# A change to a kernel

A Trainium2 kernel in Tile. Each change is traced through the code before it is run; then its result is given, and at the end why.

## The inputs

From the reference program:

~~~python
D_MODEL = 1024
BATCH = 1
SEQ = 1024
DEPTH = 1
N_ATT_HEADS = 4
ATT_DK = 64
ATT_DV = 2 * ATT_DK
ATT_QK_W = N_ATT_HEADS * 2 * ATT_DK
ATT_V_W = N_ATT_HEADS * ATT_DV
Q_BLOCK = 128
CHUNK = 128
SGU_GROUPS = 4
SGU_GROUP_DIM = 128
SGU_W = SGU_GROUPS * SGU_GROUP_DIM
IN_W = 2 * ATT_QK_W + ATT_V_W + 2 * SGU_W
BRANCH_W = ATT_V_W + SGU_W
N_EXPERTS = 16
CAP_FACTOR = 2
D_FF_EXPERT = 2048
EPS = 1e-6
kernel_name = "hybrid_diffattn_sgu_ec_moe_encoder"
_drawn_inputs = setup_inputs
def setup_inputs(seed: int = 0) -> dict:
    key = jax.random.key(seed)
    ks = jax.random.split(key, 24)
    f32 = jnp.float32
    L, D = DEPTH, D_MODEL
    nrm = lambda k, shape, scale: jax.random.normal(k, shape, f32) * scale
    return {
        "x": jax.random.normal(ks[0], (BATCH, SEQ, D), f32),
        "norm_mix_g": 1.0 + nrm(ks[1], (L, D), 0.02),
        "w_in": nrm(ks[2], (L, D, IN_W), D ** -0.5),
        "w_gate": nrm(ks[3], (L, D, 2 * D), D ** -0.5),
        "b_gate": nrm(ks[4], (L, 2 * D), 0.02),
        "lam_q1": nrm(ks[5], (L, ATT_DK), 0.1),
        "lam_k1": nrm(ks[6], (L, ATT_DK), 0.1),
        "lam_q2": nrm(ks[7], (L, ATT_DK), 0.1),
        "lam_k2": nrm(ks[8], (L, ATT_DK), 0.1),
        "subln_g": 1.0 + nrm(ks[9], (L, ATT_DV), 0.02),
        "sgu_ln_g": 1.0 + nrm(ks[10], (L, SGU_W), 0.02),
        "sgu_ln_b": nrm(ks[11], (L, SGU_W), 0.02),
        "sgu_w": nrm(ks[12], (L, SGU_GROUPS, CHUNK, CHUNK), CHUNK ** -0.5),
        "sgu_b": 1.0 + nrm(ks[13], (L, SGU_GROUPS, CHUNK), 0.02),
        "w_branch": nrm(ks[14], (L, BRANCH_W, D), (BRANCH_W // 2) ** -0.5),
        "w_out": nrm(ks[15], (L, D, D), D ** -0.5),
        "norm_ffn_g": 1.0 + nrm(ks[16], (L, D), 0.02),
        "w_router": nrm(ks[17], (L, D, N_EXPERTS), D ** -0.5),
        "w_e_gate": nrm(ks[18], (L, N_EXPERTS, D, D_FF_EXPERT), D ** -0.5),
        "w_e_up": nrm(ks[19], (L, N_EXPERTS, D, D_FF_EXPERT), D ** -0.5),
        "w_e_down": nrm(ks[20], (L, N_EXPERTS, D_FF_EXPERT, D), D_FF_EXPERT ** -0.5),
        "final_norm_g": 1.0 + nrm(ks[21], (D,), 0.02),
    }
def setup_inputs(seed=0):
    import zlib
    import numpy as np
    out = dict(_drawn_inputs(seed))
    spreads = {}
    factors = {'b_gate': 8.0,
     'lam_q1': 8.0,
     'lam_k2': 3.091,
     'subln_g': 5.011,
     'sgu_ln_g': 6.726,
     'sgu_ln_b': 7.367,
     'sgu_b': 7.644,
     'norm_ffn_g': 4.49,
     'final_norm_g': 2.749}
    for name, (base, spread) in spreads.items():
        noise = np.random.default_rng([zlib.crc32(name.encode()), seed]).standard_normal(out[name].shape)
        drawn = base * np.exp(spread * noise) if base else spread * noise
        out[name] = __import__('jax').numpy.asarray(drawn.astype(out[name].dtype))
    for name, factor in factors.items():
        out[name] = (out[name] * factor).astype(out[name].dtype)
    return out
~~~

## The kernel

This version passes the check below. Parts that the changes do not touch are left out, as marked.

~~~python
import math
from contextlib import ExitStack
import concourse.bass as bass
import concourse.tile as tile
from concourse import mybir
from concourse._compat import with_exitstack
F32 = mybir.dt.float32
F32R = mybir.dt.float32r
BF = mybir.dt.bfloat16
I32 = mybir.dt.int32
AF = mybir.ActivationFunctionType
OP = mybir.AluOpType
AX = mybir.AxisListType
S, D = 1024, 1024
H = 4
E, CAP = 16, 128
EPS = 1e-6
LAMBDA_INIT = 0.2
NSLOT = 32
NEXTRA = 16
POOLC = 768
GSA = (2,) * 10 + (3,) * 3 + (4,) * 3
MSA, ROOM, ROOM0, PF0, PF1, SA0 = 3, 36, 43, 9, 15, 1
WOS = (0, 0, 0, 0, 0, 1, 2, 3)
FY = 4
BGN, BG7, T1, T2, T3 = 4, 3, 2, 2, 4
LAG = 2
FILL = (5, 2, 1, 1) + (1, 0, 1, 0) * 7 + (1, 1, 1, 1, 1)
PU, PS_, PG, PV, PQK, PBS, PBA, PO = 0, 4, 8, 24, 28, 36, 40, 44
NPRE = 52
def slope(h):
    return 2.0 ** (-8.0 * (h + 1) / H)
def f32(ap):
    return ap.bitcast(F32)
@with_exitstack
def block_kernel(ctx, tc, x, wpre, wexp, cols, rows, sguw, out):
    nc = tc.nc
    ctx.enter_context(tc.manual_schedule())
    cst = ctx.enter_context(tc.tile_pool(name="cst", bufs=1))
    big = ctx.enter_context(tc.tile_pool(name="big", bufs=1))
    sml = ctx.enter_context(tc.tile_pool(name="sml", bufs=2))
    pre = ExitStack()
    prp = pre.enter_context(tc.tile_pool(name="prp", bufs=1))
    ext = ExitStack()
    extra = {"pool": ext.enter_context(tc.tile_pool(name="ext0", bufs=1))}
    psp = ctx.enter_context(tc.tile_pool(name="psp", bufs=1, space=bass.MemoryType.PSUM))
    drm = ctx.enter_context(tc.tile_pool(name="drm", bufs=1, space=bass.MemoryType.DRAM))
    def slot(shape, dt, name):
        return big.tile(shape, dt, name=name, tag="s", bufs=NSLOT)
    def slot2(shape, dt, name):
        return extra["pool"].tile(shape, dt, name=name, tag="s2", bufs=NEXTRA)
    def slot3(shape, dt, name):
        return extra["mid"].tile(shape, dt, name=name, tag="s3", bufs=8)
    def pbig(name, shape=(128, 1024)):
        return psp.tile(list(shape), F32, name=name, tag="P", bufs=3)
    def psml(name, shape=(128, 512)):
        return psp.tile(list(shape), F32, name=name, tag="t", bufs=2)
    mm = nc.tensor.matmul
    raw, hi, lo = {}, {}, {}
    state = {"load": 0, "split": 0, "live2": 0}
    where = {0: False, 1: False}
    NPIECE = NPRE + E * 48
    order, place = [], {}
    for j in range(E * 4 + 1):
        if j < E * 4:
            place["gu", j] = NPRE + len(order)
            order += [j * 12 + k for k in range(8)]
        if j > 0:
            place["down", j - 1] = NPRE + len(order)
            order += [(j - 1) * 12 + 8 + k for k in range(4)]
    def load(i):
        in2 = i >= NPRE and state["live2"] < NEXTRA
        state["live2"] += in2
        where[i] = in2
        t = (slot2 if in2 else slot3 if PBS < i < PBA else slot)([128, 1024], F32, "raw")
        src = wpre[i] if i < NPRE else wexp[order[i - NPRE]]
        nc.sync.dma_start(t, src)
        raw[i] = t
    def split(i):
        new = slot3 if PBS < i < PBA else slot
        h = new([128, 1024], F32R, "whi")
        l = new([128, 1024], F32R, "wlo")
        r = raw.pop(i)
        nc.scalar.activation(h, r, AF.Copy)
        nc.vector.tensor_sub(l, r, f32(h))
        hi[i], lo[i] = h, l
        state["live2"] -= where.pop(i)
    def advance(i, sa, ra, end=NPIECE):
        while state["load"] <= min(i + ra, end - 1):
            load(state["load"])
            state["load"] += 1
        while state["split"] <= min(i + sa, end - 1):
            split(state["split"])
            state["split"] += 1
    def stream(i, sa, room):
        while state["split"] <= min(i + sa, NPIECE - 1):
            if state["load"] == state["split"]:
                load(state["load"])
                state["load"] += 1
            split(state["split"])
            state["split"] += 1
        while state["load"] < NPIECE and state["load"] - state["split"] + 2 * (state["split"] - i) < room:
            load(state["load"])
            state["load"] += 1
    def take(i):
        return hi.pop(i), lo.pop(i)
    colt = cst.tile([128, 41 + 128], F32, name="colt")
    nc.gpsimd.dma_start(colt, cols)
    g_mix, b_gate, g_sub, g_ffn = colt[:, 0:8], colt[:, 8:24], colt[:, 24:25], colt[:, 25:33]
    g_fin = colt[:, 161:169]
    w_r = colt[:, 33:161].rearrange("p (k e) -> p k e", k=8)
    ramp = prp.tile([128, 128], F32, name="ramp")
    nc.gpsimd.iota(ramp, pattern=[[1, 128]], base=0, channel_multiplier=-1,
                   allow_small_or_imprecise_dtypes=True)
    ident = cst.tile([128, 128], F32, name="ident")
    nc.vector.tensor_scalar(ident, ramp, 0.0, None, op0=OP.is_equal)
    tri = cst.tile([128, 128], BF, name="tri")
    nc.vector.tensor_scalar(tri, ramp, 0.0, None, op0=OP.is_ge)
    ones_b = cst.tile([128, 128], BF, name="ones_b")
    nc.vector.memset(ones_b, 1.0)
    ones_f = cst.tile([128, 1], F32, name="ones_f")
    nc.vector.memset(ones_f, 1.0)
    slots_f = cst.tile([128, 128], F32, name="slots_f")
    nc.gpsimd.iota(slots_f, pattern=[[1, 128]], base=1, channel_multiplier=0,
                   allow_small_or_imprecise_dtypes=True)
    tabs = prp.tile([128, 1920], F32, name="tabs")
    nc.gpsimd.iota(tabs, pattern=[[1, 1920]], base=-896, channel_multiplier=-1,
                   allow_small_or_imprecise_dtypes=True)
    stat = cst.tile([128, 8, 8], F32, name="stat")
    acc_d = drm.tile([S, D], F32, name="acc_d")
    h2_d = drm.tile([S, D], F32, name="h2_d")
    gate_d = drm.tile([16, 128, 1024], F32, name="gate_d")
    stk_d = drm.tile([12, 128, 1024], F32R, name="stk_d")
    def bcast_row(t, lo_, n):
        nc.gpsimd.dma_start(t, bass.AP(tensor=rows.tensor, offset=rows.offset + lo_, ap=[[0, 128], [1, n]]))
    def rstd_of(dst, ssq, n, eng=None):
        nc.vector.tensor_scalar(dst, ssq, 1.0 / n, EPS, op0=OP.mult, op1=OP.add)
        nc.vector.reciprocal(dst, dst)
        nc.scalar.activation(dst, dst, AF.Sqrt)
    xt = []
    for t in range(8):
        v = slot([128, 1024], F32, "x")
        nc.sync.dma_start(v, x[t * 128:(t + 1) * 128, :])
        xt.append(v)
        if t == 3:
            load(0)
            load(1)
            state["load"] = 2
    hT = [(slot2([128, 1024], F32R, "hTh"), slot2([128, 1024], F32R, "hTl")) for _ in range(8)]
    def norm_x(n):
        for t in range(4 * n, 4 * n + 4):
            j = slot([128, 1024], F32, "junk")
            nc.scalar.activation(j, xt[t], AF.Square, accum_out=stat[:, 0, t:t + 1])
            rstd_of(stat[:, 1, t:t + 1], stat[:, 0, t:t + 1], D)
            nc.vector.tensor_scalar(xt[t], xt[t], stat[:, 1, t:t + 1], None, op0=OP.mult)
    def turn_x(n, k):
        p = psml("pT")
        for j in range(4):
            nc.tensor.transpose(p[:, j * 128:(j + 1) * 128], xt[4 * n + j][:, k * 128:(k + 1) * 128], ident)
        h_, l_ = hT[k][0][:, n * 512:(n + 1) * 512], hT[k][1][:, n * 512:(n + 1) * 512]
        nc.scalar.activation(h_, p, AF.Copy, scale=g_mix[:, k:k + 1])
        nc.vector.scalar_tensor_tensor(l_, p, g_mix[:, k:k + 1], f32(h_), op0=OP.mult, op1=OP.subtract)
    def gemm_k(p, w, n, k):
        ks, ns = slice(k * 128, (k + 1) * 128), slice(n * 512, (n + 1) * 512)
        (wh, wl), (rhh, rhl) = w, hT[k]
        mm(p[:, ns], wh[:, ks], rhh[:, ns], start=(k == 0), stop=False)
        mm(p[:, ns], wh[:, ks], rhl[:, ns], start=False, stop=False)
        mm(p[:, ns], wl[:, ks], rhh[:, ns], start=False, stop=(k == 7))
    def gemm_t(p, w):
        (wh, wl) = w
        for k in range(8):
            ks = slice(k * 128, (k + 1) * 128)
            rhh, rhl = hT[k]
            for a, b, first, last in ((wh, rhh, k == 0, False), (wh, rhl, False, False),
                                      (wl, rhh, False, k == 7)):
                for n in range(2):
                    mm(p[:, n * 512:(n + 1) * 512], a[:, ks], b[:, n * 512:(n + 1) * 512], start=first, stop=last)
    def gemm_n(p, lhs, ws):
        for k in range(8):
            lh, ll = lhs(k)
            wh, wl = ws[k // 2]
            wh, wl = wh[:, (k % 2) * 512:(k % 2 + 1) * 512], wl[:, (k % 2) * 512:(k % 2 + 1) * 512]
            mm(p, lh, wh, start=(k == 0), stop=False)
            mm(p, lh, wl, start=False, stop=False)
            mm(p, ll, wh, start=False, stop=(k == 7))
    norm_x(0)
    advance(PU, 0, 1)
    uT = []
    def u_out(p):
        u = slot([128, 1024], F32, "uT")
        nc.scalar.activation(u, p, AF.Gelu)
        uT.append(u)
    pu0, pu1 = pbig("pu"), pbig("pu")
    w0 = take(PU)
    for k in range(8):
        turn_x(0, k)
# ... lines 197 to 200 left out
    gemm_k(pu0, w0, 0, 7)
    w1 = take(PU + 1)
    norm_x(1)
    for k in range(8):
# ... lines 205 to 217 left out
    swt = slot([128, 4, 128], F32, "swt")
    nc.gpsimd.dma_start(swt, sguw)
    xt = w0 = w1 = None
    for b in range(2, 4):
        advance(PU + b, b - 1, b + 2)
        p = pbig("pu")
        gemm_t(p, take(PU + b))
        if b == 2:
            u_out(pu0)
# ... lines 227 to 229 left out
    def col_tok(t):
        return lambda k: (hT[k][0][:, t * 128:(t + 1) * 128], hT[k][1][:, t * 128:(t + 1) * 128])
    advance(PS_, 3, 5)
    ws = [take(PS_ + j) for j in range(4)]
    sn = []
    for t in range(8):
        p = psml("psn") if t % 2 else pbig("psn", (128, 512))
        v = slot([128, 512], F32, "sn")
        gemm_n(p, col_tok(t), ws)
        nc.scalar.activation(v, p, AF.Gelu, accum_out=stat[:, 2, t:t + 1])
        nc.vector.tensor_scalar(stat[:, 3, t:t + 1], stat[:, 2, t:t + 1], -1.0 / 512, None, op0=OP.mult)
        nc.vector.tensor_scalar(v, v, stat[:, 3, t:t + 1], None, op0=OP.add)
        jk = slot([128, 512], F32, "junk")
        nc.scalar.activation(jk, v, AF.Square, accum_out=stat[:, 4, t:t + 1])
        sn.append(v)
        if t >= 4:
            advance(PG, min(t - 4, 2), 4)
    ws = None
    rstd_of(stat[:, 5, :], stat[:, 4, :], 512)
    def norm_s(t):
        nc.vector.scalar_tensor_tensor(sn[t], sn[t], stat[:, 5, t:t + 1], lng[:, 0], op0=OP.mult, op1=OP.mult)
        nc.vector.tensor_add(sn[t], sn[t], lng[:, 1])
    lam = cst.tile([128, 4], F32, name="lam")
    lj = prp.tile([128, 64], F32, name="lj")
    for j in range(2):
        o = 512 + 128 * j
        nc.vector.scalar_tensor_tensor(lj, sgub[:, o:o + 64], 1.0, sgub[:, o + 64:o + 128], op0=OP.mult,
                                       op1=OP.mult, accum_out=lam[:, j:j + 1])
    def gate_block(b):
        advance(PG + b, GSA[b], GSA[b] + 3)
        p = pbig("pg")
        gemm_t(p, take(PG + b))
        g = slot([128, 1024], F32, "gst")
        nc.scalar.activation(g, p, AF.Sigmoid, bias=b_gate[:, b:b + 1])
        nc.gpsimd.dma_start(gate_d[b], g)
    bT = uT
    def spatial(g):
        p = pbig("pz")
        for c in range(8):
            mm(p[:, c * 128:(c + 1) * 128], sn[c][:, g * 128:(g + 1) * 128], swt[:, g, :], start=True, stop=True)
        z = slot([128, 8, 128], F32, "z")
        nc.vector.tensor_tensor(z, p.rearrange("p (c t) -> p c t", c=8),
                                sgub[:, None, g * 128:(g + 1) * 128].to_broadcast([128, 8, 128]), op=OP.add)
        nc.vector.tensor_mul(uT[g], uT[g], z.rearrange("p c t -> p (c t)"))
    for b in range(16):
# ... lines 275 to 278 left out
        if b == 2:
            nc.scalar.activation(tabs, tabs, AF.Abs)
            nc.scalar.activation(tabs, tabs, AF.Copy, scale=-1.0)
        if 2 <= b < 6:
            spatial(b - 2)
    sn = None
    nc.scalar.activation(lam[:, 0:2], lam[:, 0:2], AF.Exp)
    nc.vector.tensor_sub(lam[:, 2:3], lam[:, 1:2], lam[:, 0:1])
    nc.vector.tensor_scalar(lam[:, 2:3], lam[:, 2:3], -LAMBDA_INIT, None, op0=OP.add)
    advance(PV, 3, 6)
    ws = [take(PV + j) for j in range(4)]
    vv = [(slot([128, 8, 128], F32R, "vh"), slot([128, 8, 128], F32R, "vl")) for _ in range(H)]
    for tp in range(4):
        if tp:
            advance(PQK - 1, 1 if tp < 3 else 2, 4, PBS)
        p = pbig("pv")
        for j in range(2):
            gemm_n(p[:, j * 512:(j + 1) * 512], col_tok(2 * tp + j), ws)
        pr = p.rearrange("p (a h d) -> p a h d", a=2, h=H)
        for h, (vh, vl) in enumerate(vv):
            nc.scalar.activation(vh[:, 2 * tp:2 * tp + 2], pr[:, :, h], AF.Copy)
            nc.vector.tensor_sub(vl[:, 2 * tp:2 * tp + 2], pr[:, :, h], f32(vh[:, 2 * tp:2 * tp + 2]))
    ws = None
    bhl = []
    def split_b(g):
        bh, bl = slot([128, 1024], F32R, "bh"), slot([128, 1024], F32R, "bl")
        nc.scalar.activation(bh, bT[g], AF.Copy)
        nc.vector.tensor_sub(bl, bT[g], f32(bh))
        bT[g] = None
        bhl.append((bh, bl))
    stk = {}
    for pos, h in enumerate(reversed(range(H))):
        st = [slot([128, 1024], F32R, f"st{j}") for j in range(4)]
        for j, sc in enumerate((0.125 / slope(h), 1.0)):
            advance(PQK + 2 * pos + j, 1, 3, PBS + 1)
            p = pbig("pqk")
            gemm_t(p, take(PQK + 2 * pos + j))
            hi_, lo_ = st[2 * j], st[2 * j + 1]
            nc.scalar.activation(hi_, p, AF.Copy, scale=sc)
            nc.vector.scalar_tensor_tensor(lo_, p, sc, f32(hi_), op0=OP.mult, op1=OP.subtract)
# ... lines 319 to 328 left out
    attp = extra["mid"] = att.enter_context(tc.tile_pool(name="attp", bufs=1))
    oT = []
    steps = [(h, qt) for h in range(H) for qt in range(8)]
    PR, AA, AT, ZZ = {}, {}, {}, {}
    ssq = cst.tile([128, 32], F32, name="ssq")
    zall = cst.tile([128, 2, 32], F32, name="zall")
# ... lines 335 to 348 left out
    def biasmax(i, c):
        h, qt = steps[i]
        if c == 0:
            ZZ[i] = sml.tile([128, 8], F32, name="zz", bufs=4)
        s = slot([128, 1024], F32, "sc")
        nc.vector.tensor_tensor_reduce(s, PR[i][c], tabs[:, 896 - qt * 128:1920 - qt * 128], -slope(h), 3.0e38,
                                       op0=OP.add, op1=OP.min, accum_out=ZZ[i][:, c:c + 1])
        PR[i][c] = s
    def expo(i, c):
        s = PR[i][c]
        nc.scalar.activation(s, s, AF.Exp, bias=ZZ[i][:, c:c + 1], scale=-1.0, accum_out=zall[:, c, i:i + 1])
    def factor(i):
        zz = ZZ[i]
        nc.vector.reciprocal(zz[:, 2:3], zall[:, 1, i:i + 1])
        nc.vector.scalar_tensor_tensor(zz[:, 3:4], zz[:, 2:3], zall[:, 0, i:i + 1], lam[:, 2:3], op0=OP.mult,
                                       op1=OP.mult)
    def weight(i):
        zz = ZZ.pop(i)
        p0, p1 = PR.pop(i)
        a, b = slice(0, POOLC), slice(POOLC, 1024)
        nc.gpsimd.tensor_tensor(p1[:, a], p1[:, a], zz[:, 3:4].to_broadcast([128, POOLC]), op=OP.mult)
        nc.gpsimd.tensor_tensor(p0[:, a], p0[:, a], p1[:, a], op=OP.add)
        nc.vector.scalar_tensor_tensor(p0[:, b], p1[:, b], zz[:, 3:4], p0[:, b], op0=OP.mult, op1=OP.add)
        AA[i] = p0
    def turn(i):
        a = AA[i]
        p = pbig("pA", (128, 8, 128))
        for k in range(8):
            nc.tensor.transpose(p[:, k, :], a[:, k * 128:(k + 1) * 128], ident)
        AA[i] = p
    def a_hi(i):
        qt = steps[i][1]
        if qt % 2 == 0:
            AT[0] = attp.tile([128, 8, 256], F32R, name="aTh", bufs=2)
            AT[1] = attp.tile([128, 8, 256], F32R, name="aTl", bufs=2)
        q2 = (qt % 2) * 128
        nc.scalar.activation(AT[0][:, :, q2:q2 + 128], AA[i], AF.Copy)
    def a_lo(i):
        h, qt = steps[i]
        q2 = (qt % 2) * 128
        nc.vector.tensor_sub(AT[1][:, :, q2:q2 + 128], AA.pop(i), f32(AT[0][:, :, q2:q2 + 128]))
        if qt % 2 == 1:
            for part in range(2):
                todo.append((h, qt // 2, AT[0], AT[1], part))
    todo = []
    OA = {}
# ... lines 395 to 412 left out
    def gate_in(b):
        g = (slot3 if mids[0] else slot)([128, 1024], F32, "gin")
        nc.sync.dma_start(g, gate_d[b])
        return g
    late = []
    mids = [True]
    def flush():
        while late:
            f, *args = late.pop(0)
            f(*args)
    def finish(m, ns, p, dt):
        nc.vector.tensor_mul(m[:, ns], m[:, ns], p)
        if ns.stop == 1024:
            (nc.sync if dt < 6 else nc.gpsimd).dma_start(gate_d[8 + dt], m)
# ... lines 427 to 445 left out
    g_sub8 = cst.tile([128, 1], F32, name="g_sub8")
    nc.vector.tensor_scalar(g_sub8, g_sub, 1.0 - LAMBDA_INIT, None, op0=OP.mult)
    zinv = cst.tile([128, 32], F32, name="zinv")
    ahl = []
    def squares(h):
        sq = slot([128, 1024], F32, "sq")
        nc.scalar.activation(sq, oT[h], AF.Square)
        return sq
    def sumsq(hs, sqs):
        p = pbig("pq", (128, 32))
        for h, sq in zip(hs, sqs):
            for j in range(8):
                mm(p[:, h * 8 + j:h * 8 + j + 1], sq[:, j * 128:(j + 1) * 128], ones_f, start=True,
                   stop=True)
        c = slice(8 * hs[0], 8 * hs[-1] + 8)
        nc.vector.reciprocal(zinv[:, c], zall[:, 0, c])
        nc.vector.tensor_tensor(ssq[:, c], p[:, c], zinv[:, c], op=OP.mult)
        nc.vector.tensor_mul(ssq[:, c], ssq[:, c], zinv[:, c])
        rstd_of(ssq[:, c], ssq[:, c], 128)
        nc.vector.tensor_mul(ssq[:, c], ssq[:, c], zinv[:, c])
# ... lines 466 to 482 left out
    SQ = {}
# ... lines 484 to 498 left out
        for _ in range(FILL[i + 1] if i >= 0 else 0):
# ... lines 500 to 521 left out
    for _ in range(4):
# ... lines 523 to 525 left out
    for _ in fill:
# ... lines 527 to 533 left out
    extra["pool"] = moe.enter_context(tc.tile_pool(name="ext1", bufs=1))
    srp = moe.enter_context(tc.tile_pool(name="srp", bufs=1))
    mT = [(slot2([128, 8, 128], F32R, "mh"), slot2([128, 8, 128], F32R, "ml")) for _ in range(8)]
    state["live2"] = 16
    def branch_a(p, w, dt, ks):
        for k in ks:
            o = (dt % 2) * 512 + k * 128
            for c, (x_, y_) in enumerate(((0, 0), (0, 1), (1, 0))):
                for n in range(2):
                    ns = slice(n * 512, n * 512 + 512)
                    mm(p[:, ns], w[x_][:, o:o + 128], ahl[k][y_][:, ns], start=(k == 0 and c == 0),
                       stop=(k == 3 and c == 2))
    P, W, G = {}, {}, {}
    def mix(d):
        ga, gb = G[d]
        nc.vector.tensor_mul(ga, ga, P.pop(d))
        (nc.gpsimd if d < 6 else nc.vector).tensor_tensor(ga, ga, gb, op=OP.add)
    def spread(d):
        ga, gb = G.pop(d)
        for t, (mh, ml) in enumerate(mT):
            nc.scalar.activation(mh[:, d, :], ga[:, t * 128:(t + 1) * 128], AF.Copy)
            nc.vector.tensor_sub(ml[:, d, :], ga[:, t * 128:(t + 1) * 128], f32(mh[:, d, :]))
# ... lines 556 to 559 left out
        P[dt] = pbig("pya")
# ... lines 561 to 582 left out
    P = W = None
# ... lines 584 to 586 left out
    wr = cst.tile([128, 8, 16], F32, name="wr")
# ... lines 588 to 590 left out
    def prefetch(n):
        for _ in range(n):
            load(state["load"])
            state["load"] += 1
    aux = cst.tile([128, 8, 16, 5], BF, name="aux")
    tmp = srp.tile([128, 8, 16], F32, name="auxt")
# ... lines 597 to 600 left out
    affw = srp.tile([128, 8, 32], F32, name="affw")
    nc.vector.memset(affw, 0.0)
    aff = affw[:, :, 0:16]
    theta = cst.tile([16, 1], F32, name="theta")
    sgn = cst.tile([64, 1], F32, name="sgn")
    nc.vector.memset(sgn, -1.0)
    nc.vector.memset(sgn[0:32], 1.0)
    def sort_steps(t, n):
# ... lines 609 to 611 left out
        cur = srp.tile([64, 128], F32, name="row", bufs=2)
        nc.vector.tensor_scalar(cur[:rows_], pt[:rows_], sgn[:rows_] if t == 0 else -1.0, None, op0=OP.mult)
        yield
        dst = srp.tile([64, 128], F32, name="srt", bufs=3)
        for r in range(16):
            yield
            nc.vector.max(dst[:rows_, 8 * r:8 * r + 8], cur[:rows_])
            if r < 15:
                yield
                nx = srp.tile([64, 128], F32, name="srw", bufs=4)
# ... lines 622 to 625 left out
    def merge_steps(t):
        o = SRT.pop(t)
        if t % 2 and t < 6:
            v = srp.tile([16, 128], F32, name="bit", bufs=4)
# ... lines 630 to 632 left out
        m = srp.tile([16, 128], F32, name="bit", bufs=4)
        nc.vector.scalar_tensor_tensor(m, o, -1.0, TOP[0], op0=OP.mult, op1=OP.max)
        d = 64 if t < 7 else 0
        while d:
            nx = srp.tile([16, 128], F32, name="bit", bufs=4)
# ... lines 638 to 641 left out
            yield
            nc.vector.tensor_tensor(b[:, :, 1], a[:, :, 0], a[:, :, 1], op=OP.min)
            m = nx
            d //= 2
        TOP[0] = m
    SRT, TOP, SG, MG = {}, [None], [], []
    merged = [0]
    def start_sort(t, n):
        g = sort_steps(t, n)
        next(g)
        SG.append(g)
    turn_of = [0]
    def bg(n):
        for _ in range(n):
            if TOP[0] is None and 0 in SRT:
                TOP[0] = SRT.pop(0)
            if not MG and merged[0] + 1 in SRT and TOP[0] is not None:
                merged[0] += 1
                MG.append(merge_steps(merged[0]))
            gens = [(SG, g) for g in SG] + [(MG, g) for g in MG]
            if not gens:
                return
            turn_of[0] += 1
            of, g = gens[turn_of[0] % len(gens)]
            if next(g, gens) is gens:
                of.remove(g)
    X2, RT = {}, {}
    def load_x(t):
        xr = slot([128, 1024], F32, "xr")
        nc.sync.dma_start(xr, x[t * 128:(t + 1) * 128, :])
        X2[t] = xr
    def out_k(p, t, k, n0, nn):
        mh, ml = mT[t]
        wh, wl = wo[k]
        for a, b, f, l in ((mh, wh, k == 0, False), (mh, wl, False, False), (ml, wh, False, k == 7)):
            for n in range(nn):
                mm(p[:, n * 512:(n + 1) * 512], a[:, k, :], b[:, (n0 + n) * 512:(n0 + n + 1) * 512],
                   start=f, stop=l)
    def route_a(t, h0=0, nh=2):
        xr = X2[t]
        cs = slice(h0 * 512, (h0 + nh) * 512)
        if h0 == 0:
            RT[t] = (slot([128, 8, 128], F32, "xT"), slot([128, 1024], F32, "h2"),
                     sml.tile([128, 8], F32, name="rs", bufs=3))
        xT, h2, rs = RT[t]
        pt = pbig("pxT", (128, 4 * nh, 128))
        for k in range(4 * nh):
            nc.tensor.transpose(pt[:, k, :], xr[:, h0 * 512 + k * 128:h0 * 512 + (k + 1) * 128], ident)
        if nh == 1:
            nc.scalar.activation(xT[:, 4 * h0:4 * h0 + 4], pt, AF.Copy)
        nc.scalar.activation(h2[:, cs], xr[:, cs], AF.Square, accum_out=rs[:, 6 * h0:6 * h0 + 1])
        if nh == 2:
            nc.scalar.activation(xT, pt, AF.Copy)
        if h0 == 1:
            nc.vector.tensor_add(rs[:, 0:1], rs[:, 0:1], rs[:, 6:7])
        if h0 + nh == 2:
            rstd_of(rs[:, 1:2], rs[:, 0:1], D)
            nc.gpsimd.tensor_tensor(h2, xr, rs[:, 1:2].to_broadcast([128, 1024]), op=OP.mult)
            nc.gpsimd.tensor_tensor(h2, h2, gfb, op=OP.mult)
            nc.gpsimd.dma_start(h2_d[t * 128:t * 128 + 128, :], h2)
    PL = {}
    def logits(t, ks):
        xT = RT[t][0]
        if ks[0] == 0:
            PL[t] = psml("pl", (128, 16))
        for k in ks:
            mm(PL[t], xT[:, k, :], wr[:, k, :], start=(k == 0), stop=(k == 7))
    def route_b(t, n=0):
        rs = RT.pop(t)[2]
        pl = PL.pop(t)
        nc.vector.tensor_reduce(rs[:, 2:3], pl, axis=AX.X, op=OP.max)
        nc.vector.scalar_tensor_tensor(rs[:, 3:4], rs[:, 2:3], -1.0, rs[:, 1:2], op0=OP.mult, op1=OP.mult)
        nc.scalar.activation(aff[:, t, :], pl, AF.Exp, bias=rs[:, 3:4], scale=rs[:, 1:2], accum_out=rs[:, 4:5])
        bg(n)
        nc.vector.reciprocal(rs[:, 5:6], rs[:, 4:5])
        nc.vector.tensor_scalar(aff[:, t, :], aff[:, t, :], rs[:, 5:6], None, op0=OP.mult)
    def store_x(t):
        nc.gpsimd.dma_start(acc_d[t * 128:t * 128 + 128, :], X2[t])
    load_x(0)
    prefetch(PF0)
    for t in range(7):
        load_x(t + 1)
        p = pbig("po")
        for k in range(8):
            if k == 7 and t in (2, 4, 6):
                start_sort(t - 2, 2)
            if k == 2 and t > 0:
                route_a(t - 1)
            if k == 5 and t > 0:
                logits(t - 1, range(8))
                route_b(t - 1, 4)
# ... lines 733 to 735 left out
        store_x(t)
        state["live2"] -= 2
        prefetch(2)
    P = [pbig("po", (128, 512)) for _ in range(2)]
# ... lines 740 to 763 left out
    start_sort(7, 1)
    while SG or MG or merged[0] < 7:
        bg(1)
    nc.vector.tensor_reduce(theta, TOP[0], axis=AX.X, op=OP.min)
    mT = wo = None
    state["live2"] -= 2
    prefetch(PF1)
    pth = psml("pth", (128, 16))
    nc.tensor.transpose(pth, theta.to_broadcast([16, 128]), ident[:16, :16])
    thbb = pth[:, None, :].to_broadcast([128, 8, 16])
    gt = cst.tile([128, 8, 16], BF, name="gt")
    eq = cst.tile([128, 8, 16], BF, name="eq")
    nc.vector.tensor_tensor(gt, aff, thbb, op=OP.is_gt)
    nc.vector.tensor_tensor(eq, aff, thbb, op=OP.is_equal)
    def prefix(p, m, last, first=True):
        mm(p, tri, m, start=first, stop=False)
        for t in range(1, 8):
            mm(p[:, t:, :], ones_b, m[:, t - 1:t, :].to_broadcast([128, 8 - t, 16]), start=False,
               stop=last and t == 7)
    pg = psml("pc2", (128, 8, 16))
    prefix(pg, gt, True)
    pc = psml("pc", (128, 8, 16))
    for t in range(8):
        mm(pc, ones_b, gt[:, t:t + 1, :].to_broadcast([128, 8, 16]), start=(t == 0), stop=False)
    prefix(pc, eq, True, False)
    nc.vector.tensor_copy(aux[:, :, :, 2], aff)
    nc.vector.tensor_tensor(tmp, aff, aux[:, :, :, 2], op=OP.subtract)
    nc.vector.tensor_copy(aux[:, :, :, 3], tmp)
    nc.vector.tensor_tensor(aux[:, :, :, 4], tmp, aux[:, :, :, 3], op=OP.subtract)
    slotm = cst.tile([128, 8, 16], F32, name="slotm")
    sel = srp.tile([128, 8, 16], F32, name="sel")
    nc.vector.tensor_tensor(slotm, pg, gt, op=OP.mult)
    nc.vector.scalar_tensor_tensor(sel, pc, float(CAP), eq, op0=OP.is_le, op1=OP.mult)
    nc.vector.tensor_tensor(sel, pc, sel, op=OP.mult)
    nc.vector.tensor_add(slotm, slotm, sel)
    IDX, GV, XS, XT, HT, GU = {}, {}, {}, {}, {}, {}
    OH = {}
    def prep(e):
        oh = OH[e] = slot([128, 8, 128], BF, "oh")
        nc.vector.tensor_tensor(oh, slots_f[:, None, :].to_broadcast([128, 8, 128]),
                                slotm[:, :, e:e + 1].to_broadcast([128, 8, 128]), op=OP.is_equal)
    def gather(e):
        oh = OH.pop(e)
        pa = psml("pa", (128, 8))
        for t in range(8):
            mm(pa[:, 0:5], oh[:, t, :], aux[:, t, e, :], start=(t == 0), stop=(t == 7))
        ax = sml.tile([128, 8], F32, name="ax", bufs=3)
        nc.vector.tensor_copy(ax[:, 0:5], pa[:, 0:5])
        idx = sml.tile([128, 1], I32, name="idx", bufs=3)
        nc.vector.scalar_tensor_tensor(idx, ax[:, 0:1], 128.0, ax[:, 1:2], op0=OP.mult, op1=OP.add)
        nc.vector.tensor_add(ax[:, 5:6], ax[:, 2:3], ax[:, 3:4])
        nc.vector.tensor_add(ax[:, 6:7], ax[:, 5:6], ax[:, 4:5])
        xs = slot([128, 1024], F32, "xs")
        nc.gpsimd.indirect_dma_start(out=xs, out_offset=None, in_=h2_d[:, :],
                                     in_offset=bass.IndirectOffsetOnAxis(ap=idx[:, :1], axis=0))
        IDX[e], GV[e], XS[e] = idx, ax[:, 6:7], xs
    def xst(e, parts=(0, 1)):
        if parts[0] == 0:
            XT[e] = slot([128, 8, 128], F32R, "xh"), slot([128, 8, 128], F32R, "xl")
        xh, xl = XT[e]
        for j in parts:
            pt = psml("pxs", (128, 4, 128))
            for k in range(4):
                nc.tensor.transpose(pt[:, k, :], XS[e][:, (4 * j + k) * 128:(4 * j + k + 1) * 128], ident)
            js = slice(4 * j, 4 * j + 4)
            nc.scalar.activation(xh[:, js], pt, AF.Copy)
            nc.vector.tensor_sub(xl[:, js], pt, f32(xh[:, js]))
        if parts[-1] == 1:
            XS.pop(e)
    def gu(e, q, hooks):
        xh, xl = XT[e]
        p = pbig("pgu")
        base = place["gu", e * 4 + q]
        for k in range(8):
            if k in hooks:
                hooks[k]()
            stream(base + k, MSA, ROOM)
            wh, wl = take(base + k)
            for a, b, f, l in ((xh, wh, k == 0, False), (xh, wl, False, False), (xl, wh, False, k == 7)):
                for n in range(2):
                    mm(p[:, n * 512:(n + 1) * 512], a[:, k, :], b[:, n * 512:(n + 1) * 512], start=f, stop=l)
        hh = slot([128, 2, 512], F32, "hh")
        nc.scalar.activation(hh[:, 0], p[:, 0:512], AF.Silu)
        nc.vector.tensor_mul(hh[:, 1], hh[:, 0], p[:, 512:1024])
        HT[e, q] = hh
    Y = {}
    def turn_h(e, q):
        hh = HT[e, q]
        pt = psml("pht", (128, 4, 128))
        for f in range(4):
            nc.tensor.transpose(pt[:, f, :], hh[:, 1, f * 128:(f + 1) * 128], ident)
        ht = slot([128, 2, 4, 128], F32R, "ht")
        nc.scalar.activation(ht[:, 0], pt, AF.Copy)
        nc.vector.tensor_sub(ht[:, 1], pt, f32(ht[:, 0]))
        HT[e, q] = ht
    def down(e, q):
        ht = HT.pop((e, q))
        if q == 0:
            Y[e] = pbig("py")
        p = Y[e]
        base = place["down", e * 4 + q]
        for f in range(4):
            stream(base + f, MSA, ROOM)
            wh, wl = take(base + f)
            st, en = q == 0 and f == 0, q == 3 and f == 3
            for a, b, s_, l in ((0, wh, st, False), (0, wl, False, False), (1, wh, False, en)):
                for n in range(2):
                    mm(p[:, n * 512:(n + 1) * 512], ht[:, a, f, :], b[:, n * 512:(n + 1) * 512],
                       start=s_, stop=l)
        if q == 3 and e < E - 1:
            y = slot([128, 1024], F32, "y")
            nc.scalar.activation(y, p, AF.Copy, scale=GV[e])
            nc.gpsimd.indirect_dma_start(out=acc_d[:, :], out_offset=bass.IndirectOffsetOnAxis(
                ap=IDX[e][:, :1], axis=0), in_=y, in_offset=None, compute_op=OP.add)
            Y.pop(e)
    LAST = []
    def own_rows():
        e = E - 1
        y = slot([128, 1024], F32, "y")
        nc.vector.scalar_tensor_tensor(y, Y[e], GV[e], LAST[0], op0=OP.mult, op1=OP.add)
        j = slot([128, 1024], F32, "fj")
        rs = sml.tile([128, 8], F32, name="rs", bufs=3)
        nc.scalar.activation(j, y, AF.Square, accum_out=rs[:, 0:1])
        yield
        rstd_of(rs[:, 1:2], rs[:, 0:1], D)
        nc.vector.scalar_tensor_tensor(j, y, rs[:, 1:2], LAST[1], op0=OP.mult, op1=OP.mult)
        yield
        nc.gpsimd.indirect_dma_start(out=out[:, :], out_offset=bass.IndirectOffsetOnAxis(
            ap=IDX[e][:, :1], axis=0), in_=j, in_offset=None)
    def finals_in():
        gn = slot2([128, 1024], F32, "gn")
        p = pbig("pgn")
        for k in range(8):
            nc.tensor.transpose(p[:, k * 128:(k + 1) * 128], g_fin[:, k:k + 1].to_broadcast([128, 128]), ident)
        nc.scalar.activation(gn, p, AF.Copy)
        own = slot2([128, 1024], F32, "own")
        nc.gpsimd.indirect_dma_start(out=own, out_offset=None, in_=acc_d[:, :],
                                     in_offset=bass.IndirectOffsetOnAxis(ap=IDX[E - 1][:, :1], axis=0))
        LAST.extend((own, gn))
        for t in range(8):
            v = slot2([128, 1024], F32, "fx")
            nc.sync.dma_start(v, acc_d[t * 128:(t + 1) * 128, :])
            LAST.append(v)
    rsf = cst.tile([128, 2, 8], F32, name="rsf")
    def final_sum(t):
        j = slot([128, 1024], F32, "fj")
        nc.scalar.activation(j, LAST[2 + t], AF.Square, accum_out=rsf[:, 0, t:t + 1])
    def final_out(t):
        fx, gn = LAST[2 + t], LAST[1]
        c = slice(t, t + 1)
        rstd_of(rsf[:, 1, c], rsf[:, 0, c], D)
        nc.vector.scalar_tensor_tensor(fx, fx, rsf[:, 1, c], gn, op0=OP.mult, op1=OP.mult)
        nc.sync.dma_start(out[t * 128:(t + 1) * 128, :], fx)
    prep(0)
    gather(0)
    stream(NPRE, SA0, ROOM0)
    xst(0)
    prev = None
    for e in range(E):
        for q in range(4):
            hooks = {}
            if prev:
                hooks[4] = lambda p=prev: turn_h(*p)
            if e + 1 < E:
                hooks.update({0: {1: lambda: prep(e + 1), 6: lambda: gather(e + 1)},
                              2: {6: lambda: xst(e + 1, (0,))},
                              3: {2: lambda: xst(e + 1, (1,))}}.get(q, {}))
            elif q == 3:
                hooks[0] = finals_in
            gu(e, q, hooks)
            if (e, q) == (E - 1, 3):
                stream(NPIECE - 8, 8, ROOM)
            if prev:
                down(*prev)
            prev = (e, q)
    turn_h(*prev)
    final_sum(0)
    for t in range(FY):
        final_sum(t + 1)
        final_out(t)
    down(*prev)
    own = own_rows()
    next(own)
    for t in range(FY, 8):
        if t < 7:
            final_sum(t + 1)
        final_out(t)
        if t >= 6:
            next(own, None)
    moe.close()
def _pack(inputs):
    import numpy as np
    a = {k: np.asarray(v) for k, v in inputs.items()}
    w_in, w_gate, w_br, w_out = a["w_in"][0], a["w_gate"][0], a["w_branch"][0], a["w_out"][0]
    def cols(w):
        return [b.reshape(8, 128, 128).transpose(1, 0, 2).reshape(128, 1024)
                for b in np.split(w, w.shape[1] // 128, axis=1)]
    def wide(w):
        return [w[256 * j:256 * j + 256].reshape(2, 128, 512).transpose(1, 0, 2).reshape(128, 1024)
                for j in range(4)]
    def branch(w):
        v = w.reshape(4, 128, 4, 2, 128).transpose(2, 1, 3, 0, 4)
        return [v[j].reshape(128, 1024) for j in range(4)]
    q, k, v, u, s = (w_in[:, 512 * j:512 * j + 512] for j in range(5))
    qk = [m for pair in list(zip(cols(q), cols(k)))[::-1] for m in pair]
    pre = cols(u) + wide(s) + cols(w_gate) + wide(v) + qk + branch(w_br[512:]) + branch(w_br[:512]) \
        + [w_out[128 * j:128 * j + 128] for j in range(8)]
    wpre = np.stack(pre)
    ex = np.empty((E, 4, 12, 128, 1024), w_out.dtype)
    gate, up, down = a["w_e_gate"][0], a["w_e_up"][0], a["w_e_down"][0]
    ex[:, :, :8, :, :512] = gate.reshape(E, 8, 128, 4, 512).transpose(0, 3, 1, 2, 4)
    ex[:, :, :8, :, 512:] = up.reshape(E, 8, 128, 4, 512).transpose(0, 3, 1, 2, 4)
    ex[:, :, 8:] = down.reshape(E, 4, 4, 128, 1024)
    colv = np.concatenate([a["norm_mix_g"][0].reshape(8, 128).T, a["b_gate"][0].reshape(16, 128).T,
                           a["subln_g"][0].reshape(1, 128).T, a["norm_ffn_g"][0].reshape(8, 128).T,
                           a["w_router"][0].reshape(8, 128, 16).transpose(1, 0, 2).reshape(128, 128),
                           a["final_norm_g"].reshape(8, 128).T], axis=1)
    rowv = np.concatenate([a["sgu_ln_g"][0], a["sgu_ln_b"][0], a["sgu_b"][0].reshape(-1),
                           a["lam_q1"][0], a["lam_k1"][0], a["lam_q2"][0], a["lam_k2"][0],
                           a["norm_ffn_g"][0]])
    sguw = a["sgu_w"][0].transpose(2, 0, 1)
    return [("x", a["x"][0]), ("wpre", wpre), ("wexp", ex.reshape(E * 48, 128, 1024)), ("cols", colv),
            ("rows", rowv), ("sguw", sguw)]
def kernel(**inputs):
    import numpy as _np
    import concourse.bacc as _bacc
    from concourse.bass_utils import run_bass_kernel_spmd as _run
    nc = _bacc.Bacc("TRN2", target_bir_lowering=False, num_devices=1)
    arrays, args = {}, []
    for name, a in _pack(inputs):
        a = _np.ascontiguousarray(a)
        arrays[name] = a
        args.append(nc.dram_tensor(name, a.shape, mybir.dt.from_np(a.dtype), kind="ExternalInput").ap())
    args.append(nc.dram_tensor("out_0", (S, D), F32, kind="ExternalOutput").ap())
# ... lines 998 to 1002 left out
~~~

## The check

Each version is built for the chip and then run in the instruction-level simulator with its race detector on. The run must end, and the outputs must be finite and agree with the reference within bounds. A version can fail by a data race, a semaphore race, a deadlock, NaN or inf, wrong values, a read of memory that it has not written, or a refusal by the build. The simulator fills memory that was never written with NaN and refuses most reads of bytes that still belong to an earlier tile. Tile gives a tile its slot at its first write; tiles of one tag take their slots in the order in which the code first writes them, while other ready work may be reordered; a deadlock over slots is found when the kernel is built.

## Change 1, to the kernel above

~~~diff
--- before.py
+++ after.py
@@ -22,9 +22,9 @@
 GSA = (2,) * 10 + (3,) * 3 + (4,) * 3
 MSA, ROOM, ROOM0, PF0, PF1, SA0 = 3, 36, 43, 9, 15, 1
 WOS = (0, 0, 0, 0, 0, 1, 2, 3)
-FY = 4
 BGN, BG7, T1, T2, T3 = 4, 3, 2, 2, 4
 LAG = 2
+LEAD = 5
 FILL = (5, 2, 1, 1) + (1, 0, 1, 0) * 7 + (1, 1, 1, 1, 1)
 PU, PS_, PG, PV, PQK, PBS, PBA, PO = 0, 4, 8, 24, 28, 36, 40, 44
 NPRE = 52
@@ -93,6 +93,7 @@
             split(state["split"])
             state["split"] += 1
     def stream(i, sa, room):
+        sa += max(0, min(LEAD, (i - (NPIECE - 112)) // 16))
         while state["split"] <= min(i + sa, NPIECE - 1):
             if state["load"] == state["split"]:
                 load(state["load"])
@@ -859,61 +860,94 @@
     def down(e, q):
         ht = HT.pop((e, q))
         if q == 0:
-            Y[e] = pbig("py")
-        p = Y[e]
+            Y[e] = pbig("py") if e < E - 1 else [pbig("py", (128, 512)) for _ in range(2)]
         base = place["down", e * 4 + q]
-        for f in range(4):
-            stream(base + f, MSA, ROOM)
-            wh, wl = take(base + f)
-            st, en = q == 0 and f == 0, q == 3 and f == 3
-            for a, b, s_, l in ((0, wh, st, False), (0, wl, False, False), (1, wh, False, en)):
-                for n in range(2):
-                    mm(p[:, n * 512:(n + 1) * 512], ht[:, a, f, :], b[:, n * 512:(n + 1) * 512],
-                       start=s_, stop=l)
+        parts = ((0, 0), (0, 1), (1, 0))
+        if (e, q) != (E - 1, 3):
+            for f in range(4):
+                stream(base + f, MSA, ROOM)
+                w = take(base + f)
+                for c, (a, b) in enumerate(parts):
+                    for n in range(2):
+                        p = Y[e][:, n * 512:(n + 1) * 512] if e < E - 1 else Y[e][n]
+                        mm(p, ht[:, a, f, :], w[b][:, n * 512:(n + 1) * 512],
+                           start=q == 0 and f == 0 and c == 0, stop=q == 3 and f == 3 and c == 2)
+                if e == E - 1:
+                    next(FIN, None)
+        else:
+            ws = [take(base + f) for f in range(4)]
+            for n in range(2):
+                for f in range(4):
+                    for c, (a, b) in enumerate(parts):
+                        mm(Y[e][n], ht[:, a, f, :], ws[f][b][:, n * 512:(n + 1) * 512], start=False,
+                           stop=f == 3 and c == 2)
         if q == 3 and e < E - 1:
             y = slot([128, 1024], F32, "y")
-            nc.scalar.activation(y, p, AF.Copy, scale=GV[e])
+            nc.scalar.activation(y, Y.pop(e), AF.Copy, scale=GV[e])
             nc.gpsimd.indirect_dma_start(out=acc_d[:, :], out_offset=bass.IndirectOffsetOnAxis(
                 ap=IDX[e][:, :1], axis=0), in_=y, in_offset=None, compute_op=OP.add)
-            Y.pop(e)
-    LAST = []
-    def own_rows():
-        e = E - 1
-        y = slot([128, 1024], F32, "y")
-        nc.vector.scalar_tensor_tensor(y, Y[e], GV[e], LAST[0], op0=OP.mult, op1=OP.add)
-        j = slot([128, 1024], F32, "fj")
-        rs = sml.tile([128, 8], F32, name="rs", bufs=3)
-        nc.scalar.activation(j, y, AF.Square, accum_out=rs[:, 0:1])
-        yield
-        rstd_of(rs[:, 1:2], rs[:, 0:1], D)
-        nc.vector.scalar_tensor_tensor(j, y, rs[:, 1:2], LAST[1], op0=OP.mult, op1=OP.mult)
-        yield
-        nc.gpsimd.indirect_dma_start(out=out[:, :], out_offset=bass.IndirectOffsetOnAxis(
-            ap=IDX[e][:, :1], axis=0), in_=j, in_offset=None)
-    def finals_in():
-        gn = slot2([128, 1024], F32, "gn")
+    LAST = {}
+    rsf = cst.tile([128, 2, 8], F32, name="rsf")
+    def finals():
+        while state["load"] < NPIECE or state["live2"] >= NEXTRA - 1:
+            yield
+        gn = LAST["gn"] = slot2([128, 1024], F32, "gn")
         p = pbig("pgn")
         for k in range(8):
             nc.tensor.transpose(p[:, k * 128:(k + 1) * 128], g_fin[:, k:k + 1].to_broadcast([128, 128]), ident)
         nc.scalar.activation(gn, p, AF.Copy)
-        own = slot2([128, 1024], F32, "own")
+        p = None
+        own = LAST["own"] = slot2([128, 1024], F32, "own")
         nc.gpsimd.indirect_dma_start(out=own, out_offset=None, in_=acc_d[:, :],
                                      in_offset=bass.IndirectOffsetOnAxis(ap=IDX[E - 1][:, :1], axis=0))
-        LAST.extend((own, gn))
-        for t in range(8):
-            v = slot2([128, 1024], F32, "fx")
-            nc.sync.dma_start(v, acc_d[t * 128:(t + 1) * 128, :])
-            LAST.append(v)
-    rsf = cst.tile([128, 2, 8], F32, name="rsf")
-    def final_sum(t):
+        state["live2"] += 2
         j = slot([128, 1024], F32, "fj")
-        nc.scalar.activation(j, LAST[2 + t], AF.Square, accum_out=rsf[:, 0, t:t + 1])
-    def final_out(t):
-        fx, gn = LAST[2 + t], LAST[1]
-        c = slice(t, t + 1)
+        fx, age = LAST["fx"], []
+        yield
+        done = 0
+        while done < 8:
+            if len(fx) < 8 and state["live2"] < NEXTRA:
+                t = len(fx)
+                fx.append(slot2([128, 1024], F32, "fx"))
+                print("fx",t,state)
+                nc.sync.dma_start(fx[t], acc_d[t * 128:(t + 1) * 128, :])
+                state["live2"] += 1
+                age.append(0)
+            for t in range(len(age)):
+                age[t] += 1
+            if done < len(fx) and age[done] > 3:
+                nc.scalar.activation(j, fx[done], AF.Square, accum_out=rsf[:, 0, done:done + 1])
+                done += 1
+                LAST["squared"] = done
+            yield
+    def roots():
+        print("roots",LAST["squared"],state)
+        c = slice(LAST["rooted"], LAST["squared"])
+        LAST["rooted"] = c.stop
         rstd_of(rsf[:, 1, c], rsf[:, 0, c], D)
-        nc.vector.scalar_tensor_tensor(fx, fx, rsf[:, 1, c], gn, op0=OP.mult, op1=OP.mult)
-        nc.sync.dma_start(out[t * 128:(t + 1) * 128, :], fx)
+    def final_out():
+        print("fo",LAST["out"],LAST["rooted"],state)
+        t = LAST["out"]
+        if t < LAST["rooted"]:
+            LAST["out"] = t + 1
+            fx = LAST["fx"][t]
+            nc.vector.scalar_tensor_tensor(fx, fx, rsf[:, 1, t:t + 1], LAST["gn"], op0=OP.mult, op1=OP.mult)
+            nc.sync.dma_start(out[t * 128:(t + 1) * 128, :], fx)
+    def own_rows():
+        e = E - 1
+        y, j = slot([128, 1024], F32, "y"), slot([128, 1024], F32, "fj")
+        rs = sml.tile([128, 8], F32, name="rs", bufs=3)
+        for n in range(2):
+            ns = slice(n * 512, n * 512 + 512)
+            nc.vector.scalar_tensor_tensor(y[:, ns], Y[e][n], GV[e], LAST["own"][:, ns], op0=OP.mult, op1=OP.add)
+            nc.scalar.activation(j[:, ns], y[:, ns], AF.Square, accum_out=rs[:, 5 * n:5 * n + 1])
+        nc.vector.tensor_add(rs[:, 0:1], rs[:, 0:1], rs[:, 5:6])
+        rstd_of(rs[:, 1:2], rs[:, 0:1], D)
+        nc.vector.scalar_tensor_tensor(j, y, rs[:, 1:2], LAST["gn"], op0=OP.mult, op1=OP.mult)
+        nc.gpsimd.indirect_dma_start(out=out[:, :], out_offset=bass.IndirectOffsetOnAxis(
+            ap=IDX[e][:, :1], axis=0), in_=j, in_offset=None)
+    LAST.update(fx=[], squared=0, rooted=0, out=0)
+    FIN = finals()
     prep(0)
     gather(0)
     stream(NPRE, SA0, ROOM0)
@@ -928,28 +962,31 @@
                 hooks.update({0: {1: lambda: prep(e + 1), 6: lambda: gather(e + 1)},
                               2: {6: lambda: xst(e + 1, (0,))},
                               3: {2: lambda: xst(e + 1, (1,))}}.get(q, {}))
-            elif q == 3:
-                hooks[0] = finals_in
+            elif q:
+                for k in range(8):
+                    def hook(k=k, p=prev):
+                        if k == 4:
+                            turn_h(*p)
+                        next(FIN, None)
+                        if q == 3:
+                            roots() if k == 1 else final_out() if k > 2 else None
+                    hooks[k] = hook
             gu(e, q, hooks)
             if (e, q) == (E - 1, 3):
+                roots()
                 stream(NPIECE - 8, 8, ROOM)
             if prev:
                 down(*prev)
             prev = (e, q)
     turn_h(*prev)
-    final_sum(0)
-    for t in range(FY):
-        final_sum(t + 1)
-        final_out(t)
+    while LAST["out"] < 8:
+        if LAST["out"] == LAST["rooted"]:
+            while LAST["squared"] == LAST["rooted"]:
+                next(FIN)
+            roots()
+        final_out()
     down(*prev)
-    own = own_rows()
-    next(own)
-    for t in range(FY, 8):
-        if t < 7:
-            final_sum(t + 1)
-        final_out(t)
-        if t >= 6:
-            next(own, None)
+    own_rows()
     moe.close()
 def _pack(inputs):
     import numpy as np
~~~

### Trace

1. Hunks in diff order.
- Constants: `FY` is removed and `LEAD = 5` added.
- `stream`: `sa` grows with `i`. This touches tags `s` and `s2` and the counters `load`, `split` and `live2`.
- `down`: for e = 15, `Y[e]` becomes two `pbig("py", (128, 512))` tiles of PSUM tag `P`. The last quarter runs half by half, and `next(FIN, None)` follows each `f` of quarters 0 to 2.
- `finals`: a generator replacing `finals_in` and `final_sum`. It touches `gn`, `pgn` (tag `P`), `own`, `fj` and eight `fx`.
- `roots`, `final_out`, `own_rows`: these touch `rsf`, `fx`, `out` and both halves of `Y[15]`.
- Main loop: for e = 15 and q = 1, 2, 3 every `k` gets a hook that advances `FIN`. The tail loop is rewritten.

2. Removed name. `FY` was read only in the removed tail loops, so no printed use remains. `LAST` becomes a dict, filled by `LAST.update(fx=[], squared=0, rooted=0, out=0)` before the main loop. This closes.

3. Positions of the last pieces. NPIECE = 52 + 768 = 820. For j ≥ 1, `place["gu", j]` = 48 + 12j. That gives gu(15,0) = 768, gu(15,1) = 780, gu(15,2) = 792 and gu(15,3) = 804. The downs are down(14,3) = 776, down(15,0) = 788, down(15,1) = 800, down(15,2) = 812 and down(15,3) = 816.

4. `stream` by hand. The added term is (i − 708)//16, clipped to 0..5.
- Early, i = 600: the term is 0 and sa = 3, so split = 604. Loading stops at load + split − 2i = 36, so load = 632.
- i = 780: the term is 72//16 = 4 and sa = 7, so split = 788 and load = 808.
- i = 787: split = 795 and load = 815.
- i = 788: the term is 5 and sa = 8, so split = 797 and load stays 815.
- i = 792: split = 801 and load = 819.
- i = 793: split = 802 and load = 820 = NPIECE.

5. Does the deeper split overrun tag `s`? At sa = 3 there are 28 raw pieces, of which 16 can be in `s2`. That leaves 12 raw in `s` plus 2·4 split tiles, or 20. At sa = 8 there are 18 raw pieces: with 16 in `s2`, 2 in `s` plus 2·9 split tiles is again 20. The room formula weights a split piece as two, so steady occupancy does not grow. No fault comes from this count.

6. When does `finals` leave its gate? The gate is `while state["load"] < NPIECE or state["live2"] >= NEXTRA - 1: yield`. Its first call is at gu(15,1), k = 0. In `gu` the hook runs before `stream(base + k, ...)`. Load first equals 820 inside the `stream(793)` of gu(15,2), k = 1. So every earlier call yields, including all of gu(15,1), all four in down(15,0), and k = 0 and 1 of gu(15,2). The earliest call that can pass is gu(15,2), k = 2.

7. The latest call that can pass. `live2` cannot exceed the raw pieces outstanding. `state["live2"]` starts at 16 for `mT` and is reduced by 2 seven times and then once more, so only raw pieces count at this point. After `stream(793)`, 820 − 802 = 18 are outstanding. After `stream(797)`, in k = 5, split = 806 and 14 are outstanding. At the k = 6 hook `live2` ≤ 14 < 15, so the gate opens. Whatever the assignment of pieces to `s2`, `pgn` is first written at one of the hooks k = 2 to 6 of gu(15,2).

8. PSUM tag `P` at that moment. `bufs=3`, and slots are sized to the largest tile of the tag, so a (128, 512) tile takes a whole slot. In code order:
- gu(15,1) writes its `pgu`, and the Silu and the multiply read it.
- down(15,0) follows gu(15,1), because `prev` is (15,0). At q = 0 it executes `[pbig("py", (128, 512)) for _ in range(2)]`. Its first `f` writes both halves, which takes two slots.
- These halves are read in `own_rows`, called after the final `down(*prev)`. Both slots stay taken to the end.
- gu(15,2) writes its `p` at k = 0. This takes the third slot once the `pgu` of gu(15,1) is released.
- At a hook k in 2..6, `nc.tensor.transpose(p[:, ...], g_fin..., ident)` makes the first write of `pgn`, a fourth live tile of a three-slot tag.

9. Can one of the three be released first? The two `py` halves need down(15,1), down(15,2), down(15,3) and `own_rows`, all later in the code. The `pgu` of gu(15,2) needs its own matmuls through k = 7 and then `nc.scalar.activation(hh[:, 0], p[:, 0:512], AF.Silu)` and `nc.vector.tensor_mul(hh[:, 1], hh[:, 0], p[:, 512:1024])`. The k ≤ 7 matmuls of that tile stand after the `pgn` transposes on TensorE. The kernel enters `tc.manual_schedule()`, so the written order is the queue order. The Trainium skill states, on its TensorE page, that only weight loads are pulled ahead and that matmuls start and complete in program order. The transposes wait for a slot whose release waits for matmuls behind them, which is a cycle.

10. Did the old code have the same shape? It did not. `hooks[0] = finals_in` ran at k = 0 of gu(15,3), before that quarter's first matmul, and `Y[15]` was one tile. Live tiles were `Y[15]` and `pgn`, then `pgu`, which is three. The change adds one live slot and moves `pgn` into the middle of an accumulation. `p = None` inside `finals` comes after the transposes and does not help the first write.

11. Could scheduler freedom avoid the cycle? Moving the remaining gu(15,2) matmuls ahead of the stalled transposes would break it on TensorE. `manual_schedule` appears to exclude that, though its exact behaviour is not printed. That is the only opening.

12. `roots()` at gu(15,3), k = 1: is its slice empty? If `FIN` had passed by k = 6, the first `fx` could enter at k = 7 and reach age 4 at the third `next(FIN)` of down(15,1). `squared` would then be at least 1 and the slice non-empty. This holds if `live2` ≤ 15 at k = 7, which it is: 13 raw + 2 = 15.

13. Last `down`: its `start=False` matmuls add to groups started at q = 0. The halves sit in separate slots and hence separate banks, and no other group's start touches those banks. The `stop` flags fall at f = 3, c = 2. In `own_rows` both `accum_out` columns, 0 and 5, are written before `tensor_add` reads them. These close.

14. Weighing. The slot cycle of steps 8 and 9 follows from counts that bracket the gate between k = 2 and k = 6, every one of which lies inside the accumulation of gu(15,2). No earlier fault was found, and the `print` calls only write text at build time. The forecast is a deadlock over tag `P`, found when the kernel is built.

Verdict before the run: it deadlocks (chance of passing: 5 in 100).

### Result

The version deadlocked.

~~~text
DeadlockException: Deadlock detected!
Tile pgn_16709 (needed by I-16710, InstMatmult from kernel.py::897) is waiting for a slot of tag 'P' of pool 'psp' (bufs=3); all of that tag's slots are held by pgu_16635, py_16583, py_16584.
If the tiles on a line above must be live at the same time, raise bufs= for their tag or give some of them another tag.
  line 1035, in kernel: with tile.TileContext(nc) as tc:
~~~

## Trying a fix

Steps 8 and 9 found it: pgn_16709 is the fourth tile on tag 'P' with bufs=3, behind pgu_16635, py_16583 and py_16584. The transposes need slots elsewhere; tag `t` offers two one-bank slots, whereas `P` cannot grow within eight banks.

~~~diff
--- before.py
+++ after.py
@@ -893,8 +893,10 @@
             yield
         gn = LAST["gn"] = slot2([128, 1024], F32, "gn")
-        p = pbig("pgn")
-        for k in range(8):
-            nc.tensor.transpose(p[:, k * 128:(k + 1) * 128], g_fin[:, k:k + 1].to_broadcast([128, 128]), ident)
-        nc.scalar.activation(gn, p, AF.Copy)
+        for n in range(2):
+            p = psml("pgn")
+            for k in range(4):
+                nc.tensor.transpose(p[:, k * 128:(k + 1) * 128],
+                                    g_fin[:, 4 * n + k:4 * n + k + 1].to_broadcast([128, 128]), ident)
+            nc.scalar.activation(gn[:, n * 512:(n + 1) * 512], p, AF.Copy)
         p = None
         own = LAST["own"] = slot2([128, 1024], F32, "own")
~~~

Tag `P` now holds two `py` halves and one `pgu`. On tag `t`, the earlier `pht` is read before `pgn` in code order, so no wait points forward. The hidden risk is an empty slice in `roots()`; a gate opening at k = 6 of gu(15,2) gives slices 0:4 and 4:8. Tag `s2` reaches at most 16 of 16. A later race remains possible, but a pass is likely. Chance of passing: 88 in 100.

The patched version passed the check.

The run confirms the patch, though not on a chip: it cures the fault, and the waits it adds are only those for the two slots of tag `t`. `gn` takes two copies instead of one; no other part of the change is given up, and the `print` calls stay. That the gate opens at k = 6 is the forecast's assumption: steps 6 and 7 give only k = 2 to 6. The run does not show the hook.

## Why change 1 failed

A tile's slot is free again only after the tile's last access, and a first write that waits for a slot must not stand ahead, in its engine's queue, of work which that release needs. `bufs=3` and the message show that no slot was free here; the second half comes from the written order that `tc.manual_schedule()` keeps on TensorE. Before the change, one `Y[15]` tile and a `pgn` copied out before the quarter's first matmul kept within the count.

On a chip. The build stops while the instructions are being ordered, so no program exists and nothing reaches a chip.

The trace in hindsight. The forecast was right, and for the real cause. Steps 8 and 9 decided it, the first by the count and the second by showing that no holder could be released first. Steps 6 and 7, which bracket the hook, hold.

Step 9 says too much where it puts "the k ≤ 7 matmuls" of `pgu` after the transposes: only those from the hook's `k` on stand there, which is enough for the cycle.

Step 11 left one doubt, whether `manual_schedule()` keeps the written order. The deadlock shows that the later matmuls, the Silu and the multiply were not all moved ahead here. The message does not give the hook at which `pgn` was requested.

The failing version was never run; the patched version ran step 12's call of `roots()` and passed. No second fault showed.

To carry over. When an accumulator is split into two tiles of a shared PSUM tag, or a scratch tile of that tag is moved into a hook inside an open accumulation, count the tag's live tiles at the first write of the scratch tile. If they exceed `bufs`, the scratch tile's first write is on TensorE and `tc.manual_schedule()` fixes that engine's written order, check whether at least one holder can be released without a matmul written later; the build deadlocks when none can.
